# Two-layer encoder trunk with attention, gated mixing and Strassen-Winograd feed-forward

A Trainium2 kernel in Tile, and a series of changes to it. Each change is traced through the code, then its result is given.

Each of two layers normalises the tokens, runs attention and gated mixing branches, and ends in a gated feed-forward of width 2048. Matrix operands are split into a high and a low float32r part, and TensorE forms a product from three matmuls, as in `mm3`. For the first 1024 tokens the feed-forward uses a seven-product Strassen-Winograd scheme: `Up` makes 16 blocks of `actd`, and four rounds read them back, three in this scheme and the last directly. Weight tiles are staged by DMA, split by `W.ensure` and summed in place by `W.presum`. `spool` has 48 slots under tag `s` and `tpool` five under tag `t`; Tile's tracked dependencies and slot releases order the engines.

## The inputs

The reference program's inputs, by name, type and shape:

~~~text
x_prompt: float32 [1, 1024, 1024]
x_sample: float32 [1, 256, 1024]
attn_norm_g: float32 [2, 1024]
w_in: float32 [2, 1024, 3840]
q_norm_g: float32 [2, 64]
k_norm_g: float32 [2, 64]
sg_norm_g: float32 [2, 512]
sg_w: float32 [2, 8, 128, 128]
sg_b: float32 [2, 8, 128]
w_branch_a: float32 [2, 512, 1024]
w_branch_b: float32 [2, 512, 1024]
w_mix_out: float32 [2, 1024, 1024]
ffn_norm_g: float32 [2, 1024]
w_up: float32 [2, 1024, 4096]
conv_w: float32 [2, 3, 4096]
conv_b: float32 [2, 4096]
w_down: float32 [2, 2048, 1024]
final_norm_g: float32 [1024]
~~~

## The kernel

This version passes the check below. Parts that the changes do not touch are left out, as marked.

~~~python
import math
from contextlib import ExitStack
import numpy as np
import concourse.bass as bass
import concourse.tile as tile
from concourse import mybir
from concourse._compat import with_exitstack
from concourse.masks import make_identity
F32 = mybir.dt.float32
F32R = mybir.dt.float32r
AF = mybir.ActivationFunctionType
ALU = mybir.AluOpType
AX = mybir.AxisListType
P = 128
D = 1024
S_P, S_S = 1024, 256
NT = S_P + S_S
DEPTH = 2
TILE_ORDER = "mmmmmmAmm2A1t"
LAST_ORDER = "mmmmmmmAm21tAAu3AAv"
DFF = 2048
HD = 64
NH = 8
GRID_W = 64
EPS = 1e-6
GO = (0, 512, 1024)
GN = (512, 512, 256)
GORDER = (2, 0, 1)
NTILE = NT // P
TILES_PER_LAYER = 94
MIX_TILES = 46
SPLITS_PER_LAYER = MIX_TILES + 22 * 4 + 4
CQ, CK, CV, CU, CVS, CGA, CGB = 0, 512, 640, 768, 1280, 1792, 2816
C_ATT, C_FFN, C_FIN, C_SG, C_CW, C_CB = 0, 16, 32, 40, 48, 48 + 192
NCV = 48 + 192 + 64
class FM:
    def __init__(self, alloc, nk, dt, name):
        self.nk, self.dt, self.name, self.alloc = nk, dt, name, alloc
        self.slots = [None, None, None]
    def per(self, g):
        return min(self.nk, 2 if g < 2 else 4)
    def make(self, g):
        if self.slots[g] is None:
            per = self.per(g)
            self.slots[g] = [
                self.alloc([P, per, GN[g]], self.dt, f"{self.name}_{g}_{i}")
                for i in range(self.nk // per)
            ]
        return self
    def slot(self, g, i):
        return self.slots[g][i]
    def ch(self, g, k):
        per = self.per(g)
        return self.slots[g][k // per][:, k % per, :]
    def tok(self, t, k):
        g = min(t // 4, 2)
        o = t * P - GO[g]
        return self.ch(g, k)[:, o : o + P]
class FMR:
    def __init__(self, hi, lo, per=2):
        self.h, self.l, self.per, self.n = hi, lo, per, per * len(hi)
    def hi(self, k):
        return self.h[k // self.per][:, k % self.per]
    def lo(self, k):
        return self.l[k // self.per][:, k % self.per]
class SOp:
    def __init__(self, alloc, np, name):
        self.alloc, self.np, self.name = alloc, np, name
        self.a, self.b, self.c, self.d = ([None] * np for _ in range(4))
        self.s = None
    def pair(self, x, i):
        t = getattr(self, x)
        t[i] = [self.alloc([P, 2, 512], F32R, f"{self.name}{x}{j}{i}") for j in "hl"]
        return t[i]
    def b22(self, i):
        self.d[i] = self.alloc([P, 2, 512], F32R, f"{self.name}d{i}")
        return self.d[i]
    def sample(self):
        n = self.np // 2
        self.s = [[self.alloc([P, 4, 256], F32R, f"{self.name}s{j}{i}") for i in range(n)] for j in "hl"]
        return self.s
    def get(self, what, i):
        if what == "B22":
            return self.d[i][:, 0], self.d[i][:, 1]
        t, j = {"B11": ("a", 0), "B21": ("a", 1), "T1": ("b", 0), "T4": ("b", 1), "T3": ("c", 0), "T2": ("c", 1)}[what]
        h, l = getattr(self, t)[i]
        return h[:, j], l[:, j]
    def smp(self, k):
        return self.s[0][k // 4][:, k % 4], self.s[1][k // 4][:, k % 4]
LEFT = {"A11": (0, 0), "A21": (0, 1), "A12": (1, 0), "A22": (1, 1), "S2": (2, 0), "S3": (2, 1), "S4": (3, 0), "S1": (3, 1)}
@with_exitstack
def encoder_trunk(ctx, tc, xT, wts, sgw, sgb, cvec, qkg, rope, yT):
    nc = tc.nc
    ctx.enter_context(tc.manual_schedule())
    cpool = ctx.enter_context(tc.tile_pool(name="cpool", bufs=1))
    spool = ctx.enter_context(tc.tile_pool(name="spool", bufs=48))
    tpool = ctx.enter_context(tc.tile_pool(name="tpool", bufs=5))
    smpool = ctx.enter_context(tc.tile_pool(name="smpool", bufs=4))
    dpool = ctx.enter_context(tc.tile_pool(name="dpool", bufs=1, space=bass.MemoryType.DRAM))
    psum = []
    def psum_layout(doubles):
# ... lines 102 to 105 left out
        for n, bufs in (("p2", doubles), ("p1", 8 - 2 * doubles)):
            if bufs:
                psum.append(
                    tc.alloc_tile_pool(name=n, bufs=bufs, space=bass.MemoryType.PSUM, reuse_waits="tile")
                )
    psum_layout(2)
    def salloc(shape, dt, name):
        return spool.tile(shape, dt, name=name, tag="s")
    def talloc(shape, dt, name):
        return tpool.tile(shape, dt, name=name, tag="t")
    def two():
        return psum[0].tile([P, S_P], F32, name="two", tag="two")
    def one():
        return psum[-1].tile([P, 512], F32, name="one", tag="one")
    ident = cpool.tile([P, P], F32, name="ident")
    make_identity(nc, ident)
    ones_r = cpool.tile([P, P], F32R, name="ones_r")
    ones = ones_r.bitcast(F32)
    nc.vector.memset(ones, 1.0)
    warm = cpool.tile([P, 1], F32, name="warm")
    nc.scalar.activation(out=warm, in_=ones[:, 0:1], func=AF.Identity)
    nhalf = cpool.tile([P, 16], F32, name="nhalf")
    nc.vector.memset(nhalf, -0.5)
    cv = cpool.tile([P, NCV], F32, name="cv")
# ... lines 130 to 138 left out
    class Weights:
# ... lines 140 to 146 left out
        def fetch(self, upto):
            while self.nst < min(upto, DEPTH * TILES_PER_LAYER):
                for _ in self.fetch_parts(1):
                    pass
        def fetch_parts(self, parts):
            i = self.nst
            t = spool.tile([P, 1024], F32, name=f"st{i}", tag="s")
# ... lines 154 to 156 left out
            for j in range(parts):
                c = slice(j * n, (j + 1) * n)
                nc.sync.dma_start(out=t[:, c], in_=wts[i][:, c])
                yield
        def presum(self, eng=None):
            kind, r = plan[self.nsp]
            if kind != "c" or self.summed == r:
                return
            self.summed = r
            eng = eng or nc.gpsimd
            ta, tb = self.st[r], self.st[r + 1]
            a11, a21, a12, a22 = ta[:, :512], ta[:, 512:], tb[:, :512], tb[:, 512:]
            eng.tensor_tensor(out=a22, in0=a21, in1=a22, op=ALU.add)
            eng.tensor_tensor(out=a21, in0=a11, in1=a21, op=ALU.subtract)
            eng.tensor_tensor(out=a11, in0=a22, in1=a11, op=ALU.subtract)
            eng.tensor_tensor(out=a12, in0=a12, in1=a11, op=ALU.subtract)
        def split(self, engs, parts=1):
# ... lines 174 to 182 left out
            hi = spool.tile([P, 1024], F32R, name=f"wh{i}", tag="s")
            lo = spool.tile([P, 1024], F32R, name=f"wl{i}", tag="s")
# ... lines 185 to 187 left out
            for j in range(parts):
# ... lines 189 to 195 left out
                yield
        def ensure(self, upto, engs=None):
            while self.nsp < min(upto, len(plan)):
                for _ in self.split(engs or (nc.gpsimd,)):
                    pass
        def __getitem__(self, i):
            return self.hl[i]
    W = Weights()
    both = (nc.vector, nc.gpsimd)
    def wk(i, j, n):
        hi, lo = W[i]
        return hi[:, j * n : (j + 1) * n], lo[:, j * n : (j + 1) * n]
    def mm3(out, whi, wlo, mhi, mlo, start, stop, more=False):
        nc.tensor.matmul(out=out, lhsT=whi, rhs=mhi, start=start, stop=False, skip_group_check=more)
        nc.tensor.matmul(out=out, lhsT=whi, rhs=mlo, start=False, stop=False, skip_group_check=more)
        nc.tensor.matmul(out=out, lhsT=wlo, rhs=mhi, start=False, stop=stop, skip_group_check=more)
    def split_hi(out, in_):
        nc.scalar.copy(out=out, in_=in_)
    def split_lo(out, in_, hi, eng):
        eng.tensor_tensor(out=out, in0=in_, in1=hi.bitcast(F32), op=ALU.subtract)
    def rsqrt_small(dst, src, n):
        nc.gpsimd.tensor_tensor(out=dst, in0=src, in1=nhalf[:, :n], op=ALU.pow)
    deferred = []
    def pop_deferred():
        if deferred:
            deferred.pop(0)()
    def flush_deferred():
        while deferred:
            deferred.pop(0)()
    rstd_t = cpool.tile([P, 16], F32, name="rstd_t")
    class Norm:
        def __init__(self, x, gcol, hhi, hlo):
            self.x, self.gcol, self.hhi, self.hlo = x, gcol, hhi, hlo
            self.acc, self.diag = {}, {}
            self.rb = None
# ... lines 231 to 260 left out
        def pair(self, g, i):
            if self.hhi is not None:
                self.parts(g, 2 * i)
                self.parts(g, 2 * i + 1)
            self.squares(g, i)
        def stat(self, g):
# ... lines 267 to 276 left out
            v = smpool.tile([P, 4], F32, name="nv", tag="nv")[:, :nt]
# ... lines 278 to 282 left out
        def spread(self, g):
            nt = GN[g] // P
            r = rstd_t[:, 4 * g : 4 * g + nt]
            r2 = smpool.tile([P, 2, 4], F32R, name="r2", tag="r2")
# ... lines 287 to 326 left out
    def feature_group(ps, g, wb, ahi, alo, nk):
        out = ps[0][:, GO[g] : GO[g] + GN[g]] if g < 2 else ps[1][:, : GN[2]]
        for k in range(nk):
            whi, wlo = wb(k)
            mm3(out, whi, wlo, ahi.ch(g, k), alo.ch(g, k), k == 0, k == nk - 1)
    def feature_chunk(wb, ahi, alo, nk, order=GORDER):
        ps = (two(), one())
        for g in order:
            feature_group(ps, g, wb, ahi, alo, nk)
        return ps
    def times(out, ps, in1):
# ... lines 338 to 342 left out
        ]
    def run(fs):
        for f in fs:
            f()
    def token_rows(ps, t, wi, per, n):
        for k in range(8):
            token_k(ps, t, k, wi, per, n)
            yield k
    def token_k(ps, t, k, wi, per, n):
        whi, wlo = wk(wi + k // per, k % per, n)
        nc.tensor.matmul(out=ps, lhsT=hhi.tok(t, k), rhs=whi, start=(k == 0), stop=False)
        nc.tensor.matmul(out=ps, lhsT=hhi.tok(t, k), rhs=wlo, start=False, stop=False)
        nc.tensor.matmul(out=ps, lhsT=hlo.tok(t, k), rhs=whi, start=False, stop=(k == 7))
    def move_x(src, dst, xx, g, load, only=None):
        per = xx.per(g)
        for i in range(8 // per) if only is None else (only,):
            d = (src if load else dst)[i * per * P : (i + 1) * per * P, GO[g] : GO[g] + GN[g]].rearrange(
                "(c p) n -> p c n", p=P
            )
            if load:
                nc.sync.dma_start(out=xx.slot(g, i), in_=d)
            else:
                nc.sync.dma_start(out=d, in_=xx.slot(g, i))
# ... lines 366 to 393 left out
    for l in range(DEPTH):
# ... lines 395 to 397 left out
        else:
            xs_dram = dpool.tile([D, NT], F32, name="xspill")
# ... lines 400 to 402 left out
        sgw_t = spool.tile([P, 1024], F32, name="sgw_t", tag="s")
        nc.sync.dma_start(out=sgw_t, in_=sgw[l])
        sgb_t = spool.tile([P, 4, P], F32, name="sgb_t", tag="s")
# ... lines 406 to 409 left out
        def vs_mm(t, last=False):
            vps[t] = one()
            for k in token_rows(vps[t], t, wb0, 2, 512):
                if last and k % 2 == 1:
                    W.ensure(wb0 + 4 + k // 2 + 1, both)
        def vs_post(t):
# ... lines 416 to 420 left out
            ss = smpool.tile([P, 1], F32, name="vss", tag="vss")
            nc.scalar.activation(out=sq, in_=dst, func=AF.Square, accum_out=ss)
            v = smpool.tile([P, 1], F32, name="vv", tag="vv")
# ... lines 424 to 426 left out
            r = smpool.tile([P, 1], F32, name="vr", tag="vr")
# ... lines 428 to 530 left out
        for c in range(8):
# ... lines 532 to 543 left out
            d = dpool.tile([P, NT], F32, name=f"tbd{l}_{c}")
# ... lines 545 to 548 left out
        for i in range(2):
            r = spool.tile([P, 2, 8, HD], F32, name=f"rope{i}", tag="s")
# ... lines 551 to 561 left out
        for c in range(8):
# ... lines 563 to 567 left out
            d = dpool.tile([P, NT], F32, name=f"gad{l}_{c}")
            nc.sync.dma_start(out=d, in_=sg)
            ga_d.append(d)
        def rope1(src, nh, i, t, tmp):
# ... lines 572 to 575 left out
            ss = smpool.tile([P, 8], F32, name="qss", tag="qss")
            r = smpool.tile([P, 8], F32, name="qr", tag="qr")
# ... lines 578 to 625 left out
            def __init__(self, t):
                self.t = t
            def mm(self):
                self.ps = one()
                for _ in token_rows(self.ps, self.t, qi, 2, 512):
                    yield
            def s1(self):
                tmp = talloc([P, 1280], F32, "rt")
                self.t3, self.r = rope1(self.ps, NH, 0, self.t, tmp)
            def s2(self):
                self.t3 = rope2(self.t3, self.r, NH)
# ... lines 637 to 655 left out
            def __init__(self, t):
                self.t = t
            def mm(self):
                self.ps = one()
                for _ in token_rows(self.ps[:, :256], self.t, kvi, 4, 256):
                    pass
# ... lines 662 to 681 left out
            def s2(self):
                self.t3 = rope2(self.t3, self.r, 2)
# ... lines 684 to 700 left out
        class Unit:
# ... lines 702 to 707 left out
            def scores(self, a):
# ... lines 709 to 717 left out
                m = smpool.tile([P, 1], F32, name="mx", tag="mx")
# ... lines 719 to 722 left out
            def expo(self, a):
# ... lines 724 to 729 left out
                s = smpool.tile([P, 1], F32, name="sm", tag="sm")
# ... lines 731 to 735 left out
            def scale(self, a):
                r = smpool.tile([P, 1], F32, name="rs", tag="rs")
# ... lines 738 to 779 left out
            def out1(self):
                ps = self.po
                self.ot = ot = smpool.tile([P, 2, P], F32, name="ot", tag="ot", bufs=2)
                nc.scalar.copy(out=ot[0:64, 0], in_=ps[64:128, 0:128])
                nc.scalar.copy(out=ot[64:128, 0], in_=ps[0:64, 128:256])
# ... lines 785 to 804 left out
        def stage(f, n):
            if n < nh:
                u, a = heads[n]
                f(u, a)
        def attention_step(n):
# ... lines 810 to 818 left out
            if n % 2 == 1:
                stage(Unit.scale, n + 1)
            if n >= 6 and n % 2 == 0:
                heads[n - 6][0].out3()
            if n >= 3:
                heads[n - 3][0].pv(1 - n % 2)
            if n >= 5 and n % 2 == 1:
                heads[n - 5][0].out2()
            if n >= 4 and n % 2 == 0:
                heads[n - 4][0].out1()
            stage(Unit.transposes, n)
            stage(Unit.expo, n + 2)
        W.ensure(qi + 2)
        jobs = [KVTile(t) for t in torder] + [QTile(t) for t in torder]
        n = NTILE
        for i, job in enumerate(jobs[:n]):
# ... lines 835 to 839 left out
            job.s1()
        W.ensure(qi + 4, both)
        mm = first_queries(jobs[n], jobs[n + 1])
        next(mm)
        jobs[n - 2].tr()
        jobs[n - 1].s2()
        next(mm)
        jobs[n].s1()
        next(mm)
        jobs[n - 1].tr()
        jobs[n].s2()
# ... lines 851 to 853 left out
        def do(c, i):
            nonlocal step
            if c == "m":
                if i not in mms:
                    mms[i] = jobs[i].mm()
                next(mms[i])
            elif c in "tu":
                jobs[i - 2].tr()
            elif c == "v":
                jobs[i - 1].tr()
            elif c in "23":
                jobs[i - 1].s2()
            elif c == "1":
                jobs[i].s1()
            elif i >= n + 3:
                attention_step(step)
                step += 1
# ... lines 871 to 878 left out
        for n in range(step, nh):
            attention_step(n)
            if 24 <= n < 40:
                if n % 4 == 0:
                    prep = W.split((nc.gpsimd,), 4)
                next(prep)
        units[-3].out3()
        u = units[-2]
# ... lines 887 to 899 left out
        def load_gates(c):
            a = talloc([P, NT], F32, "ga_s")
            b = talloc([P, NT], F32, "tb_s")
            nc.sync.dma_start(out=a, in_=ga_d[c])
            nc.sync.dma_start(out=b, in_=tb_d[c])
            gates[c] = (a, b)
# ... lines 906 to 913 left out
        def put(op, k, buf):
            for g in range(3):
                src = buf[:, GO[g] : GO[g] + GN[g]]
                split_hi(op[g].hi(k), src)
                split_lo(op[g].lo(k), src, op[g].hi(k), nc.gpsimd)
        def merge(c, tile_i, op, k, later, mid=None):
            ps = (two(), one())
            for g in (2, 0, 1):
                if g == 1 and mid is not None:
                    mid()
                feature_group(ps, g, lambda k: wk(tile_i, (c % 2) * 4 + k, P), ohi, olo, 4)
            a, b = gates.pop(c)
            def fin():
                put(op, k, a)
                if c + 2 < 8:
                    load_gates(c + 2)
            fs = times(a, ps, a) + [
                lambda: nc.gpsimd.tensor_tensor(out=a, in0=a, in1=b, op=ALU.add),
                fin,
            ]
            if later:
                deferred.extend(fs)
            else:
                run(fs)
        def accumulate(op, g, oc, wblock, xx):
            ps = one()[:, : GN[g]]
# ... lines 940 to 946 left out
        def round_mid(op, tile_i, xx):
            wblock = lambda oc, k: wk(tile_i + oc // 4, (oc % 4) * 2 + k, P)
            for oc in range(8):
                for g in range(3):
                    accumulate(op, g, oc, wblock, xx)
                if oc % 4 == 3:
                    W.ensure(tile_i + oc // 4 + 4)
            flush_deferred()
        def round_last(op, tile_i, xx, nm, final=False, hook=None, order=None):
            n = op[0].n
            per = 8 // n
            wblock = lambda oc, k: wk(tile_i + oc // per, (oc % per) * n + k, P)
            W.ensure(tile_i + n)
            order = order or ((0, 1, 2) if final else GORDER)
            eng = nc.vector if final else nc.gpsimd
            add = None
            for gi, g in enumerate(order):
                p = order[gi - 1] if gi else None
                for oc in range(8):
# ... lines 966 to 969 left out
                    if hook is not None:
                        hook(gi, g, oc)
                        continue
                    if final and gi and oc == 2:
                        nm.stat(p)
                        nm.spread(p)
                    if final and gi and oc == 3 + gi:
                        nm.bcast(p)
                        deferred.extend(nm.finish(p, yT))
                    if not final and gi == 1 and oc == 4:
                        nm.stat(p)
                    if oc % 2 == 1:
# ... lines 982 to 984 left out
                        if final:
                            add = nm.squares(g, oc // 2, eng, True)
                        elif gi > 0:
                            nm.squares(g, oc // 2, eng)
                    if not final and gi == 0 and oc == 7:
                        for i in range(4):
                            nm.squares(g, i, eng)
                    if not final and gi == 2 and oc == 1:
                        nm.spread(order[0])
                    if gi == 2 and oc % per == per - 1:
                        W.ensure(tile_i + 4 + oc // per + 1, (nc.vector,))
            if final:
                add()
# ... lines 998 to 1001 left out
                nm.bcast(2)
                run(nm.finish(2, yT))
            flush_deferred()
        load_gates(0)
# ... lines 1006 to 1013 left out
        merge(1, wi, m0, 1, False)
        W.ensure(wi + 4)
        m1 = operand(2, "m1")
        merge(2, wi + 1, m1, 0, False)
        merge(3, wi + 1, m1, 1, True)
        W.ensure(wi + 5)
        round_mid(m0, wi + 2, x)
        m0 = None
        m2 = operand(4, "m2")
        for c in range(4, 8):
            merge(c, wi + 4 + (c - 4) // 2, m2, c - 4, c == 7)
            if c % 2 == 1:
                W.ensure(wi + 8 + (c - 4) // 2)
        round_mid(m1, wi + 6, x)
        kG = vG = qT = m1 = None
        norm = Norm(x, C_FFN + 8 * l, None, None)
        hop = SOp(salloc, 4, "h")
        xs2 = dpool.tile([D, NT], F32, name="xmid")
        def hnorm(g, k):
            xk = x.ch(g, k)
            nc.vector.scalar_tensor_tensor(
                out=xk, in0=xk, scalar=cv[:, norm.gcol + k : norm.gcol + k + 1],
                in1=norm.rb[:, GO[g] : GO[g] + GN[g]], op0=ALU.mult, op1=ALU.mult,
            )
        def split2(t, src, eng):
            split_hi(t[0], src)
            split_lo(t[1], src, t[0], eng)
        def h_sample(i):
            for k in range(4 * i, 4 * i + 4):
                hnorm(2, k)
            if i == 0:
                hop.sample()
            split2((hop.s[0][i], hop.s[1][i]), x.slot(2, i), nc.gpsimd)
        def h_pair(g, i):
            for k in (2 * i, 2 * i + 1):
                hnorm(g, k)
        def split_both(t, src, dve=0):
            split_hi(t[0], src)
            return [
                lambda j=j, e=e: split_lo(t[1][:, j], src[:, j], t[0][:, j], e)
                for j, e in ((dve, nc.vector), (1 - dve, nc.gpsimd))
            ]
        def b22(o, i, op, eng):
            d = op.b22(i)
            split_hi(d[:, 0], o[:, 1])
            split_lo(d[:, 1], o[:, 1], d[:, 0], eng)
        def sums_first(e, o, eng, steps=False):
            todo = [
                lambda out=out, a=a, b=b: eng.tensor_tensor(out=out, in0=a, in1=b, op=ALU.subtract)
                for out, a, b in (
                    (e[:, 0], o[:, 0], e[:, 0]), (o[:, 0], o[:, 1], o[:, 0]), (o[:, 1], o[:, 1], e[:, 0])
                )
            ]
            return todo if steps else run(todo)
        def sum_t4(e, o, eng):
            eng.tensor_tensor(out=e[:, 1], in0=e[:, 1], in1=o[:, 1], op=ALU.subtract)
        def h_hook(gi, g, oc):
            i = oc // 2
            if oc % 2 == 1 and not (g == 2 and oc % 4 == 1):
                move_x(None, xs2, x, g, False, only=i if g < 2 else oc // 4)
            if oc % 2 == 1:
                norm.squares(g, i, nc.gpsimd if gi == 2 and oc < 4 else nc.vector)
            if gi == 0:
                if oc % 2 == 1:
                    W.ensure(wi + 13 + i)
            elif gi == 1:
                if oc == 2:
                    norm.stat(1)
                elif oc == 3:
                    norm.spread(1)
                    W.presum()
                elif oc == 5:
                    norm.bcast(1)
                    W.ensure(wi + 17)
                elif oc > 5:
                    h_pair(1, oc - 6)
            else:
                if oc == 0:
                    norm.stat(2)
                    h_pair(1, 2)
                elif oc == 1:
                    norm.spread(2)
                    h_pair(1, 3)
                elif oc == 2:
                    norm.bcast(2)
                    h_sample(0)
                elif oc == 3:
                    h_sample(1)
                elif oc < 6:
                    for q in (2 * oc - 8, 2 * oc - 7):
                        b22(x.slot(1, q), q, hop, nc.gpsimd)
                    if oc == 5:
                        W.ensure(wi + 18)
        W.ahead = 4
        round_last(m2, wi + 8, x, norm, hook=h_hook, order=(1, 2, 0))
        wi += 12
        m2 = ohi = olo = None
        class Product:
            def __init__(self, v, b0, op):
                self.v, self.b0, self.op = v, b0, op
                self.x = self.y = self.z = self.s = None
            def w(self, what, i):
                t, half = LEFT[what]
                hi, lo = W[self.v[t]]
                o = half * 512 + (self.b0 + i) * P
                return hi[:, o : o + P], lo[:, o : o + P]
            def mm(self, out, left, right, more=False):
                for i in range(self.op.np):
                    whi, wlo = self.w(left, i)
                    bhi, blo = self.op.get(right, i)
                    mm3(out, whi, wlo, bhi, blo, not more and i == 0, i == self.op.np - 1, more)
            def first(self):
                self.x, self.y = one(), one()
                for i in range(self.op.np):
                    for out, left, right in ((self.x, "A11", "B11"), (self.y, "A12", "B21")):
                        mm3(out, *self.w(left, i), *self.op.get(right, i), i == 0, i == self.op.np - 1)
            def direct_steps(self):
                self.s = one()
                n = 2 * self.op.np
                for m, ws in enumerate((("A11", "A12"), ("A21", "A22"))):
                    out = self.s[:, 256 * m : 256 * m + 256]
                    for k in range(n):
                        mm3(out, *self.w(ws[k % 2], k // 2), *self.op.smp(k), k == 0, k == n - 1)
                        if k % (n // 2) == n // 2 - 1:
                            yield
            def direct(self):
                for _ in self.direct_steps():
                    pass
            def p6(self):
                self.mm(self.x, "S2", "T2", True)
            def p5(self):
                self.z = one()
                self.mm(self.z, "S1", "T1")
            def p7(self):
                self.mm(self.x, "S3", "T3", True)
            def p4(self):
                self.mm(self.y, "A22", "T4")
            def p3(self):
                self.mm(self.z, "S4", "B22", True)
        final = l == DEPTH - 1
        actd = dpool.tile([DFF, NT], F32, name="actd")
        class Up:
            def __init__(self, j, v):
                self.j, self.p = j, Product(v, 0, hop)
                self.raw = [None, None]
                self.raw_s = None
                self.dst = [None, None]
                self.tap = [None, None]
            def alloc_raw(self, m):
                if self.raw[m] is None:
                    if self.j == 0:
                        t = talloc([P, NT], F32, "raw")
                        self.raw[m] = t[:, :S_P]
                    else:
                        self.raw[m] = salloc([P, S_P], F32, "raw")
                return self.raw[m]
            def part(self, m, half):
                return self.alloc_raw(m)[:, 512 * half : 512 * half + 512]
            def snap(self, m, half):
                nc.scalar.copy(out=self.part(m, half), in_=self.p.x)
            def add(self, m, half, ps, src=None):
                o = self.part(m, half)
                nc.vector.tensor_tensor(out=o, in0=o if src is None else src, in1=ps, op=ALU.add)
            def sample(self):
                if self.raw_s is None:
                    self.raw_s = salloc([P, 2, S_S], F32, "raw_s")
                nc.scalar.copy(out=self.raw_s, in_=self.p.s.rearrange("p (m n) -> p m n", n=S_S))
            def c22(self):
                self.snap(1, 0)
                self.add(1, 1, self.p.z, self.part(1, 0))
            def c21(self):
                self.add(1, 0, self.p.y)
            def c12(self):
                self.add(0, 1, self.p.z)
            def conv(self, m):
                c = self.j + 16 * m
                c0 = C_CW + l * 96 + c
                w0, w1, w2 = (cv[:, c0 + 32 * i : c0 + 32 * i + 1] for i in range(3))
                bias = cv[:, C_CB + l * 32 + c : C_CB + l * 32 + c + 1]
                d = self.dst[m] = talloc([P, NT], F32, "conv")
                r, rs = self.raw[m], self.raw_s[:, m]
                nc.scalar.activation(out=d[:, :S_P], in_=r, func=AF.Identity, scale=w1, bias=bias)
                nc.scalar.activation(out=d[:, S_P:], in_=rs, func=AF.Identity, scale=w1, bias=bias)
                self.tap[m] = (w0, w2)
            def taps(self, m):
                for _ in self.tap_steps(m):
                    pass
            def tap_steps(self, m):
                d, r, rs = self.dst[m], self.raw[m], self.raw_s[:, m]
                self.raw[m] = None
                for src, o, n in ((r, 0, S_P), (rs, S_P, S_S)):
                    for shift, w in ((-1, self.tap[m][0]), (1, self.tap[m][1])):
                        a, b = (1, n) if shift < 0 else (0, n - 1)
                        nc.vector.scalar_tensor_tensor(
                            out=d[:, o + a : o + b], in0=src[:, a + shift : b + shift], scalar=w,
                            in1=d[:, o + a : o + b], op0=ALU.mult, op1=ALU.add,
                        )
                        if n == S_P:
                            yield
            def gelu(self):
                nc.scalar.activation(out=self.dst[0], in_=self.dst[0], func=AF.Gelu_apprx_tanh)
            def act(self):
                g, v = self.dst
                nc.vector.tensor_tensor(out=v, in0=v, in1=g, op=ALU.mult)
                nc.sync.dma_start(out=actd[self.j * P : (self.j + 1) * P], in_=v)
                self.dst = self.raw_s = None
        class Round:
            def __init__(self, r, alloc):
                self.r, self.alloc = r, alloc
                self.op = SOp(salloc, 2, f"a{r}")
            def load(self):
                rows = slice(4 * self.r * P, (4 * self.r + 4) * P)
                self.e = [self.alloc([P, 2, 512], F32, "ae") for _ in range(2)]
                self.o = [self.alloc([P, 2, 512], F32, "ao") for _ in range(2)]
                self.sm = salloc([P, 4, S_S], F32, "as")
                for i in range(2):
                    for t, o in ((self.e[i], 0), (self.o[i], 512)):
                        rr = slice((4 * self.r + 2 * i) * P, (4 * self.r + 2 * i + 2) * P)
                        nc.sync.dma_start(out=t, in_=actd[rr, o : o + 512].rearrange("(c p) n -> p c n", p=P))
                nc.sync.dma_start(out=self.sm, in_=actd[rows, S_P:].rearrange("(c p) n -> p c n", p=P))
            def sample(self, eng):
                s = self.op.sample()
                split2((s[0][0], s[1][0]), self.sm, eng)
                self.sm = None
            def pairs(self, x):
                los = []
                for i in range(2):
                    los += split_both(self.op.pair(x, i), (self.o if x == "c" else self.e)[i], 1 if x == "c" else 0)
                run(los)
            def early(self):
                self.pairs("a")
                self.sample(nc.vector)
                for i in range(2):
                    b22(self.o[i], i, self.op, nc.vector)
            def sums(self):
                out = []
                for i in range(2):
                    e, o = self.e[i], self.o[i]
                    out += sums_first(e, o, nc.vector, True)
                    out.append(lambda e=e, o=o: sum_t4(e, o, nc.vector))
                return out
            def direct_steps(self):
                n = f"a{self.r}"
                g = [[[None] * 2, [None] * 2] for _ in range(2)]
                def step(h, i):
                    t = [salloc([P, 2, 512], F32R, f"{n}{j}{h}{i}") for j in "hl"]
                    g[h][0][i], g[h][1][i] = t
                    run(split_both(t, (self.e, self.o)[h][i]))
                def smp():
                    self.sample(nc.gpsimd)
                    self.plain = [FMR(*g[0]), FMR(*g[1]), FMR(self.op.s[0], self.op.s[1], 4)]
                return [smp] + [lambda h=h, i=i: step(h, i) for h in range(2) for i in range(2)]
        v0 = wi
        psum_layout(0)
        def group_tiles(j):
            return [v0 + i for i in ((0, 1, 4, 5), (2, 3, 6, 7))[j]] if j < 2 else [v0 + 4 * j + i for i in range(4)]
        ups = [Up(j, group_tiles(j)) for j in range(2)]
        d0, d1 = (u.p.direct_steps() for u in ups)
        next(d0)
        next(d0)
        norm.stat(0)
        next(d0)
        next(d0)
        norm.spread(0)
        next(d1)
        norm.bcast(0)
        for _ in d1:
            pass
        los = []
        for i in range(4):
            h_pair(0, i)
            run(los)
            los = split_both(hop.pair("a", i), x.slot(0, i))
        run(los)
        for u in ups:
            u.p.first()
        los = []
        for i in range(4):
            sums_first(x.slot(0, i), x.slot(1, i), nc.vector)
            sum_t4(x.slot(0, i), x.slot(1, i), nc.gpsimd)
            run(los)
            los = split_both(hop.pair("c", i), x.slot(1, i), 1)
            if i == 1:
                ups[0].snap(0, 0)
        run(los)
        ups[0].p.p6()
        for i in range(4):
            if i == 2:
                ups[0].snap(0, 1)
            e = x.slot(0, i)
            h, lo = hop.pair("b", i)
            for j, eng in ((0, nc.vector), (1, nc.gpsimd)):
                split_hi(h[:, j], e[:, j])
                split_lo(lo[:, j], e[:, j], h[:, j], eng)
        for u in ups:
            u.sample()
        ups[1].snap(0, 0)
        W.presum(nc.vector)
        W.ensure(v0 + 7)
        x = None
        for u in ups:
            u.add(0, 0, u.p.y)
        prev = None
        rounds = [Round(r, salloc if r == 0 else talloc) for r in range(4)]
        for j in range(16):
            v = v0 + 4 * j
            if j < 2:
                u = ups[j]
            else:
                u = Up(j, group_tiles(j))
                u.p.first()
                u.p.direct()
            if j == 1:
                u.p.p6()
                u.snap(0, 1)
                u.p.p5()
                u.p.p7()
                u.c22()
            if j > 0:
                prev.conv(0)
                prev.conv(1)
                if j > 1:
                    u.snap(0, 0)
                    W.ensure(v + 4)
                prev.taps(0)
                prev.gelu()
                if j > 1:
                    u.add(0, 0, u.p.y)
                prev.taps(1)
                prev.act()
                if j > 1:
                    u.sample()
                W.ensure(v + 5)
            if j == 15:
                rounds[0].load()
            if j > 1:
                u.p.p6()
                u.snap(0, 1)
            if j != 1:
                u.p.p5()
                u.p.p7()
                u.c22()
            W.ensure(v + (8 if j == 0 else 6))
            if j == 15:
                rounds[0].early()
            W.presum()
            u.p.p4()
            u.c21()
            u.p.p3()
            u.c12()
            prev = u
        x = FM(salloc, 8, F32, "xd")
        for g in (0, 2, 1):
            x.make(g)
            move_x(xs2, None, x, g, True)
        run(rounds[0].sums())
        rounds[0].pairs("c")
        rounds[0].pairs("b")
        hop = None
        def add_x(g, k, ps):
            dst = x.ch(g, k)
            nc.vector.tensor_tensor(out=dst, in0=dst, in1=ps, op=ALU.add)
        wi = v0 + 64
        last = None
        todo = []
        def pop(fs):
            if fs:
                f = fs.pop(0)
                if f is not None:
                    f()
        for r in range(3):
            rd = rounds[r]
            nx = rounds[r + 1]
            for q in range(2):
                ps = [Product(range(wi, wi + 4), 2 * m, rd.op) for m in range(2)]
                for m, p in enumerate(ps):
                    k = 4 * q + 2 * m
                    p.first()
                    p.direct()
                    add_x(0, k, p.x)
                    add_x(0, k, p.y)
                    add_x(2, k, p.s[:, :256])
                    add_x(2, k + 1, p.s[:, 256:])
                    if m == 0:
                        W.ensure(wi + 4)
                    if r == 0 and q == 1:
                        if m == 0:
                            prev.act()
                            nx.load()
                        else:
                            nx.early()
                W.ensure(wi + 5)
                if r == 0 and q == 0:
                    t0, t1 = prev.tap_steps(0), prev.tap_steps(1)
                    todo += [lambda: prev.conv(0), lambda: next(t0), lambda: next(t0), lambda: next(t0, None),
                             lambda: (prev.gelu(), prev.conv(1)), lambda: next(t1), lambda: next(t1),
                             lambda: next(t1, None)]
                elif q == 0 and r < 2:
                    nx.load()
                    todo += [None, None, lambda: nx.pairs("a"), None, lambda: nx.sample(nc.gpsimd), None,
                             lambda: b22(nx.o[0], 0, nx.op, nc.vector), lambda: b22(nx.o[1], 1, nx.op, nc.vector)]
                elif r < 2:
                    todo += nx.sums()
                elif q:
                    nx.load()
                    todo += [None] * 4 + nx.direct_steps()
                for m, p in enumerate(ps):
                    k = 4 * q + 2 * m
                    p.p6()
                    add_x(1, k, p.x)
                    pop(todo)
                    p.p5()
                    p.p7()
                    add_x(1, k + 1, p.x)
                    add_x(1, k + 1, p.z)
                    pop(todo)
                    if m == 1:
                        W.ensure(wi + 6)
                        W.presum()
                    p.p4()
                    add_x(0, k + 1, p.x)
                    add_x(0, k + 1, p.y)
                    pop(todo)
                    p.p3()
                    add_x(1, k, p.z)
                    pop(todo)
                wi += 4
            while todo:
                pop(todo)
            if r < 2:
                nx.pairs("c")
                nx.pairs("b")
        last = nx.plain
        if not final:
            hhi, hlo = FM(salloc, 8, F32R, "hhn"), FM(salloc, 8, F32R, "hln")
            norm = Norm(x, C_ATT + 8 * (l + 1), hhi, hlo)
        else:
            hhi = hlo = None
            norm = Norm(x, C_FIN, None, None)
        rounds = rd = nx = None
        round_last(last, wi, x, norm, final)
        psum_layout(None if final else 2)
        last = None
def _pack_weights(w_in, wa, wb, wm, wu, wd):
    w_in = w_in.reshape(8, P, -1)
    out = []
    def cols(w, c0, n, ks):
        return w[ks, :, c0 : c0 + n].transpose(1, 0, 2).reshape(P, -1)
    def kblock(w, c0):
        return cols(w, c0, P, slice(0, 8))
    for i in range(4):
        out.append(cols(w_in, CVS, 512, slice(2 * i, 2 * i + 2)))
    for c in range(4):
        out.append(kblock(w_in, CU + c * P))
    def branch(w, c):
        w4 = w.reshape(4, P, D)
        return np.concatenate([cols(w4, (c + j) * P, P, slice(0, 4)) for j in range(2)], axis=1)
    for c in range(0, 8, 2):
        out.append(kblock(w_in, CGB + c * P))
        out.append(branch(wb, c))
# ... lines 1474 to 1480 left out
    def rnd(w, r):
        wr = w.reshape(-1, P, D)[2 * r : 2 * r + 2]
        a = wr.reshape(2, P, 8, P).transpose(1, 2, 0, 3)
        return [a[:, :4].reshape(P, 1024), a[:, 4:].reshape(P, 1024)]
# ... lines 1485 to 1490 left out
    def last4(w):
        w = w.transpose(1, 2, 0, 3)
        return [w[:, 2 * i : 2 * i + 2].reshape(P, 1024) for i in range(4)]
    out.extend(last4(wm.reshape(8, P, 8, P)[4:]))
    def group(w, ks, ms):
        for par in range(2):
            blocks = [
                w[k[par], :, m[j] * P : (m[j] + 1) * P] for j in range(2) for m in ms for k in ks
            ]
            out.append(np.concatenate(blocks, axis=1))
# ... lines 1501 to 1510 left out
def _rope_tables():
    half = HD // 2
    t = np.arange(S_P)
    freq = np.float32(10000.0) ** (-np.arange(0, half, 2).astype(np.float32) / np.float32(half))
    freq = freq.astype(np.float32)
# ... lines 1516 to 1537 left out
    def fcol(v):
        return v.reshape(-1, P).T
# ... lines 1540 to 1554 left out
_INS = ["xT", "wts", "sgw", "sgb", "cvec", "qkg", "rope"]
def kernel(**inputs):
# ... lines 1557 to 1564 left out
    for name in _INS:
        arr = lay[name]
        arrays[f"in_{name}_dram"] = arr
        args.append(
            nc.dram_tensor(f"in_{name}_dram", arr.shape, mybir.dt.from_np(arr.dtype), kind="ExternalInput").ap()
        )
    args.append(nc.dram_tensor("out_0_dram", (D, NT), F32, kind="ExternalOutput").ap())
# ... lines 1572 to 1575 left out
    return (
        np.ascontiguousarray(y[:S_P])[None],
        np.ascontiguousarray(y[S_P:])[None],
    )
~~~

## The check

Each version is built for the chip and then run in the instruction-level simulator with its race detector on. The run must end, and the outputs must be finite and agree with the reference within bounds. A version can fail by a data race (a PSUM bank conflict among them), a semaphore race, a deadlock, NaN or inf, wrong values, a read of memory that it has not written, or a refusal by the build. The simulator fills memory that was never written with NaN and refuses most reads of bytes that still belong to an earlier tile. Tile gives a tile its slot at its first write; tiles of one tag take their slots in the order in which the code first writes them, while other ready work may be reordered; a deadlock over slots is found when the kernel is built.

## Change 1, to the kernel above

~~~diff
--- before.py
+++ after.py
@@ -1329,6 +1329,8 @@
                 u.p.p5()
                 u.p.p7()
                 u.c22()
+                W.ensure(v + 6)
+                W.presum()
             if j > 0:
                 prev.conv(0)
                 prev.conv(1)
@@ -1367,7 +1369,9 @@
             x.make(g)
             move_x(xs2, None, x, g, True)
         run(rounds[0].sums())
+        W.ensure(v0 + 67)
         rounds[0].pairs("c")
+        W.ensure(v0 + 68)
         rounds[0].pairs("b")
         hop = None
         def add_x(g, k, ps):
@@ -1400,16 +1404,15 @@
                         if m == 0:
                             prev.act()
                             nx.load()
-                        else:
-                            nx.early()
                 W.ensure(wi + 5)
                 if r == 0 and q == 0:
                     t0, t1 = prev.tap_steps(0), prev.tap_steps(1)
                     todo += [lambda: prev.conv(0), lambda: next(t0), lambda: next(t0), lambda: next(t0, None),
                              lambda: (prev.gelu(), prev.conv(1)), lambda: next(t1), lambda: next(t1),
                              lambda: next(t1, None)]
-                elif q == 0 and r < 2:
-                    nx.load()
+                elif q == 0 and r < 2 or q and r == 0:
+                    if r:
+                        nx.load()
                     todo += [None, None, lambda: nx.pairs("a"), None, lambda: nx.sample(nc.gpsimd), None,
                              lambda: b22(nx.o[0], 0, nx.op, nc.vector), lambda: b22(nx.o[1], 1, nx.op, nc.vector)]
                 elif r < 2:
@@ -1424,8 +1427,8 @@
                     pop(todo)
                     p.p5()
                     p.p7()
+                    add_x(1, k + 1, p.z)
                     add_x(1, k + 1, p.x)
-                    add_x(1, k + 1, p.z)
                     pop(todo)
                     if m == 1:
                         W.ensure(wi + 6)
@@ -1440,6 +1443,8 @@
                 wi += 4
             while todo:
                 pop(todo)
+            if r == 0:
+                run(nx.sums())
             if r < 2:
                 nx.pairs("c")
                 nx.pairs("b")
~~~

The change splits and presums weights earlier at `j == 1`, splits more of them before `rounds[0].pairs("c")` and `pairs("b")`, spreads `nx.early()` over `todo` followed by `nx.sums()`, and swaps two `add_x` calls. Two things are to be checked: whether the new first-write order of `s` tiles lets every `spool` slot free, and whether `pairs("a")` and `b22` read `nx.e` and `nx.o` before `nx.sums()` overwrites them.

At `j == 1`, `v` is `v0 + 4`, so the new `W.ensure(v + 6)` splits entries `v0 + 8` and `v0 + 9`. Between `u.c22()` and the old calls no `s` tile is first written: `conv` takes `t` tiles, and `snap` and `sample` there are under `j > 1`. Apart from tiles staged further ahead, live are 32 tiles of `hop`, the first product's `raw_s`, three of `ups[1]`, four halves of `v0 + 3` and `v0 + 7`, four new halves and `st[r]`, `st[r + 1]`: 46 of 48. After the `j` loop `hop` is read out. Ten tiles of `x`, 12 of `rounds[0]`, three of the last product, eight weight halves and eight from `pairs` make 41. At `r == 0`, `q == 1`, after both `first` and `direct`, ten tiles of `x`, ten of `rounds[0].op` (`b`, `c`, `d`), at most ten weight halves, `nx.sm` and eight tiles from `todo` make 39.

`nx.load()` stands at `q == 1`, `m == 0`. The eight entries of `todo` meet eight pops, with `pairs("a")` third and the two `b22` last. `run(nx.sums())` follows `while todo`, so both read `nx.e` and `nx.o` before the in-place sums, and `pairs("c")` and `pairs("b")` read after them. The swapped `add_x` calls add the same two terms, and `p.z` is not written again until `p3`.

Verdict: it passes the check.

Result: the version passed the check.

## Change 2, to the kernel above

~~~diff
--- before.py
+++ after.py
@@ -1196,11 +1196,7 @@
                 nc.scalar.activation(out=d[:, S_P:], in_=rs, func=AF.Identity, scale=w1, bias=bias)
                 self.tap[m] = (w0, w2)
             def taps(self, m):
-                for _ in self.tap_steps(m):
-                    pass
-            def tap_steps(self, m):
                 d, r, rs = self.dst[m], self.raw[m], self.raw_s[:, m]
-                self.raw[m] = None
                 for src, o, n in ((r, 0, S_P), (rs, S_P, S_S)):
                     for shift, w in ((-1, self.tap[m][0]), (1, self.tap[m][1])):
                         a, b = (1, n) if shift < 0 else (0, n - 1)
@@ -1208,8 +1204,7 @@
                             out=d[:, o + a : o + b], in0=src[:, a + shift : b + shift], scalar=w,
                             in1=d[:, o + a : o + b], op0=ALU.mult, op1=ALU.add,
                         )
-                        if n == S_P:
-                            yield
+                self.raw[m] = None
             def gelu(self):
                 nc.scalar.activation(out=self.dst[0], in_=self.dst[0], func=AF.Gelu_apprx_tanh)
             def act(self):
@@ -1397,24 +1392,18 @@
                     if m == 0:
                         W.ensure(wi + 4)
                     if r == 0 and q == 1:
-                        if m == 0:
-                            prev.act()
-                            nx.load()
-                        else:
-                            nx.early()
+                        prev.conv(m)
+                        prev.taps(m)
+                        (prev.act if m else prev.gelu)()
                 W.ensure(wi + 5)
-                if r == 0 and q == 0:
-                    t0, t1 = prev.tap_steps(0), prev.tap_steps(1)
-                    todo += [lambda: prev.conv(0), lambda: next(t0), lambda: next(t0), lambda: next(t0, None),
-                             lambda: (prev.gelu(), prev.conv(1)), lambda: next(t1), lambda: next(t1),
-                             lambda: next(t1, None)]
-                elif q == 0 and r < 2:
-                    nx.load()
-                    todo += [None, None, lambda: nx.pairs("a"), None, lambda: nx.sample(nc.gpsimd), None,
-                             lambda: b22(nx.o[0], 0, nx.op, nc.vector), lambda: b22(nx.o[1], 1, nx.op, nc.vector)]
+                if q == 0:
+                    if r < 2:
+                        nx.load()
+                        todo += [None, None, lambda: nx.pairs("a"), None, lambda: nx.sample(nc.gpsimd), None,
+                                 lambda: b22(nx.o[0], 0, nx.op, nc.vector), lambda: b22(nx.o[1], 1, nx.op, nc.vector)]
                 elif r < 2:
                     todo += nx.sums()
-                elif q:
+                else:
                     nx.load()
                     todo += [None] * 4 + nx.direct_steps()
                 for m, p in enumerate(ps):
~~~

The change folds `tap_steps` into `taps`, moves the last `Up`'s `conv`, `taps`, `gelu` and `act` to `q == 1` of the first round, and loads `rounds[1]` at `q == 0`. Two things are to be checked: whether the five `tpool` slots serve `nx.e`, `nx.o` and both `conv` tiles in the new order, and whether `taps` reads `raw` and `raw_s` while their slots are still held.

`rounds[1]` allocates with `talloc`, so `nx.load()` at `r == 0`, `q == 0` fills four of the five `t` slots: two `ae` and two `ao`. `todo` then runs `pairs("a")` and `b22`, but `nx.sums()`, `nx.pairs("c")` and `nx.pairs("b")` still have to read all four. At `q == 1`, `m == 0`, `prev.conv(0)` takes the fifth slot. At `m == 1`, `prev.conv(1)` asks for a sixth.

The first `conv` tile is read by `prev.act()`, whose multiply also needs the second, so it cannot free. The `ae` and `ao` tiles need the `split_hi` copies of `pairs`, written after `conv(1)` on ScalarE, and `tc.manual_schedule()` makes each engine issue its instructions in the order written. The sums stand behind `taps(1)` on VectorE, which waits for the same missing tile. All five slots are held by work behind the waiting activation.

`taps` keeps `r` and `rs` as locals, and a release depends on all accessors, so `raw` and `raw_s` are held while read. The circle over `t` is what stops the build.

Verdict: it deadlocks.

Result: the version deadlocked.

~~~text
DeadlockException: Deadlock detected!
Tile conv_11768 (needed by I-11769, InstActivation from kernel.py::1195) is waiting for a slot of tag 't' of pool 'tpool' (bufs=5); all of that tag's slots are held by ae_11550, ae_11551, ao_11552, ao_11553, conv_11717.
If the tiles on a line above must be live at the same time, raise bufs= for their tag or give some of them another tag.
  line 1561, in kernel: with _tile.TileContext(nc) as tc:
~~~

## Change 3, on top of change 1

~~~diff
--- before.py
+++ after.py
@@ -1326,11 +1326,6 @@
             if j == 1:
                 u.p.p6()
                 u.snap(0, 1)
-                u.p.p5()
-                u.p.p7()
-                u.c22()
-                W.ensure(v + 6)
-                W.presum()
             if j > 0:
                 prev.conv(0)
                 prev.conv(1)
@@ -1348,16 +1343,15 @@
                 W.ensure(v + 5)
             if j == 15:
                 rounds[0].load()
-            if j > 1:
+            if j != 1:
                 u.p.p6()
                 u.snap(0, 1)
-            if j != 1:
-                u.p.p5()
-                u.p.p7()
-                u.c22()
-            W.ensure(v + (8 if j == 0 else 6))
             if j == 15:
                 rounds[0].early()
+            u.p.p5()
+            u.p.p7()
+            u.c22()
+            W.ensure(v + (8 if j == 0 else 6))
             W.presum()
             u.p.p4()
             u.c21()
~~~

The change gives `j == 1` the shared `p5`, `p7`, `c22` and `ensure` calls, runs `p6` and `snap(0, 1)` there for every `j != 1`, and puts `rounds[0].early()` ahead of `p5`. Two things are to be checked: whether each product adds S2·T2 into `p.x` exactly once, and whether `spool` slots free in order with `early()` writing its tiles before `c22` writes `raw`.

Before the `j` loop the code already calls `ups[0].p.p6()` and then `ups[0].snap(0, 1)`. `p6` is `self.mm(self.x, "S2", "T2", True)`, and with `more` true every matmul has `start=False`. In the loop the guard was `j > 1`; it is now `j != 1`, which also admits `j == 0`, where `u` is `ups[0]`. So `p6` runs a second time on the same `p.x`. The Trainium skill's page "PSUM — Partial Sum Buffer" states that a matmul without `first_mm` adds where the bit is set, and the ScalarE read by `snap` clears no bit. `p.x` becomes A11·B11 plus twice S2·T2.

The second `snap(0, 1)` stores that sum over the right one, and after `p7` `c22` carries it into both halves of `raw[1]`. The 256 sample columns go through `p.s` and stay right.

At `j == 15`, `first` and `direct` have ended the reads of `hop.a` and `hop.s`. Twenty `hop` tiles, `raw[0]`, `raw_s`, eight weight halves, five loaded tiles and eight from `early()` make 43 of 48 besides staged tiles. Slots are not the fault; three of the four halves in the first product's `raw` are wrong.

Verdict: it gives wrong values.

Result: the version gave wrong values.

~~~text
output 0 (1, 1024, 1024): relative error 6.169e-01 (under 2e-2 is asked for); farthest at (0, 782, 185): 8.546272277832031 for -5.232625961303711
output 1 (1, 256, 1024): relative error 3.496e-06 (under 2e-2 is asked for); farthest at (0, 56, 847): -1.1068971157073975 for -1.1068090200424194
~~~

## Change 4, on top of change 1

~~~diff
--- before.py
+++ after.py
@@ -1330,7 +1330,6 @@
                 u.p.p7()
                 u.c22()
                 W.ensure(v + 6)
-                W.presum()
             if j > 0:
                 prev.conv(0)
                 prev.conv(1)
~~~

The change removes the `W.presum()` that follows the early `W.ensure(v + 6)` at `j == 1`, leaving the sums to the later call in the same iteration. Two things are to be checked: whether no `split` consumes the `"c"` entry of `plan` before that later `W.presum()` has run, and whether `st[r]` and `st[r + 1]` keep their `spool` slots until then without blocking other tiles.

At `j == 1`, `v` is `v0 + 4`, and the early `W.ensure(v + 6)` leaves `nsp` at `v0 + 10`. The calls that follow in this iteration, `W.ensure(v + 5)` and `W.ensure(v + 6)`, ask for `v0 + 9` and `v0 + 10`, so `while self.nsp < min(upto, len(plan))` does not enter. The later `W.presum()` therefore reads the same `plan[self.nsp]` that the removed call read, finds `self.summed` not yet equal to `r`, and makes the four sums on the same default engine, `nc.gpsimd`. The next split is `W.ensure(v + 4)` at `j == 2`, after it. Until then that group's product uses only `A11`, `A21`, `A12` and `A22`, the unsummed tiles `v0 + 8` and `v0 + 9`.

`presum` works in place on `st[r]` and `st[r + 1]`, so it neither takes nor frees a slot. In the version it starts from those two tiles also stay until the splits at `j == 2`. Between the two positions no `s` tile is first written: `conv` takes `t` tiles, and `snap`, `add` and `sample` there are under `j > 1`. Slot demand is unchanged.

Verdict: it passes the check.

Result: the version passed the check.
